# A change to a kernel

A Trainium2 kernel in Tile. Each change is traced through the code before it is run; then its result is given, and at the end why.

## The inputs

From the reference program:

~~~python
D_MODEL = 1024
BATCH = 1
SEQ = 512
DEPTH = 1
GRID_W = 64
CTX_LEN = 256
N_ADA = 6
DIFF_HEADS = 8
DIFF_DH = 64
Q_W = 2 * DIFF_HEADS * DIFF_DH
K_W = 2 * DIFF_HEADS * DIFF_DH
V_W = DIFF_HEADS * 2 * DIFF_DH
ATTN_OUT = V_W
Q_BLK = 128
ROPE_BASE = 10000.0
SGU_CHUNK = 128
SGU_GROUPS = 8
SGU_W = 1024
SGU_GROUP_W = SGU_W // SGU_GROUPS
Z_W = 2 * SGU_W
GATE_W = 2 * D_MODEL
IN_W = Q_W + K_W + V_W + Z_W + GATE_W
PEER_HEADS = 8
PEER_N_KEYS = 128
PEER_N_EXPERTS = PEER_N_KEYS * PEER_N_KEYS
PEER_TOPK = 16
PEER_PK_DIM = 128
PEER_Q_DIM = 2 * PEER_PK_DIM
PEER_BLK = 128
RMS_EPS = 1e-6
kernel_name = 'hybrid_diffattn_sgu_peer_dit_layer'
_drawn_inputs = setup_inputs
def setup_inputs(seed: int = 0) -> dict:
    key = jax.random.key(seed)
    ks = jax.random.split(key, 28)
    D = D_MODEL
    def nrm(k, shape, scale):
        return jax.random.normal(k, shape, jnp.float32) * scale
    return {
        'x': nrm(ks[0], (BATCH, SEQ, D), 1.0),
        'c': nrm(ks[1], (BATCH, D), 1.0),
        'ctx': nrm(ks[2], (BATCH, CTX_LEN, D), 1.0),
        'c_ctx': nrm(ks[3], (D,), 1.0),
        'w_ada': nrm(ks[4], (DEPTH, D, N_ADA * D), 0.2 * D ** -0.5),
        'b_ada': nrm(ks[5], (DEPTH, N_ADA * D), 0.02),
        'g_pre_mix': 1.0 + nrm(ks[6], (DEPTH, D), 0.02),
        'g_post_mix': 1.0 + nrm(ks[7], (DEPTH, D), 0.02),
        'g_pre_ffn': 1.0 + nrm(ks[8], (DEPTH, D), 0.02),
        'g_post_ffn': 1.0 + nrm(ks[9], (DEPTH, D), 0.02),
        'w_in': nrm(ks[10], (DEPTH, D, IN_W), D ** -0.5),
        'b_gate': nrm(ks[11], (DEPTH, GATE_W), 0.02),
        'lambda_q1': nrm(ks[12], (DEPTH, DIFF_DH), 0.1),
        'lambda_k1': nrm(ks[13], (DEPTH, DIFF_DH), 0.1),
        'lambda_q2': nrm(ks[14], (DEPTH, DIFF_DH), 0.1),
        'lambda_k2': nrm(ks[15], (DEPTH, DIFF_DH), 0.1),
        'subln_g': 1.0 + nrm(ks[16], (DEPTH, 2 * DIFF_DH), 0.02),
        'sgu_ln_g': 1.0 + nrm(ks[17], (DEPTH, SGU_W), 0.02),
        'sgu_ln_b': nrm(ks[18], (DEPTH, SGU_W), 0.02),
        'sgu_w': nrm(ks[19], (DEPTH, SGU_GROUPS, SGU_CHUNK, SGU_CHUNK), SGU_CHUNK ** -0.5),
        'sgu_b': 1.0 + nrm(ks[20], (DEPTH, SGU_GROUPS, SGU_CHUNK), 0.02),
        'w_branch_attn': nrm(ks[21], (DEPTH, ATTN_OUT, D), ATTN_OUT ** -0.5),
        'w_branch_sgu': nrm(ks[22], (DEPTH, SGU_W, D), SGU_W ** -0.5),
        'w_out': nrm(ks[23], (DEPTH, D, D), D ** -0.5),
        'peer_w_query': nrm(ks[24], (DEPTH, D, PEER_HEADS * PEER_Q_DIM), D ** -0.5),
        'peer_sub_keys': nrm(ks[25], (DEPTH, 2, PEER_N_KEYS, PEER_PK_DIM), PEER_PK_DIM ** -0.5),
        'peer_u': nrm(ks[26], (DEPTH, PEER_N_EXPERTS, D), D ** -0.5),
        'peer_v': nrm(ks[27], (DEPTH, PEER_N_EXPERTS, D), D ** -0.5),
    }
def setup_inputs(seed=0):
    import zlib
    import numpy as np
    out = dict(_drawn_inputs(seed))
    spreads = {}
    factors = {'g_pre_mix': 6.108,
     'g_post_mix': 7.556,
     'g_pre_ffn': 2.878,
     'g_post_ffn': 8.0,
     'b_gate': 8.0,
     'lambda_q1': 4.827,
     'lambda_k1': 2.951,
     'lambda_q2': 8.0,
     'lambda_k2': 4.675,
     'subln_g': 8.0,
     'sgu_ln_g': 8.0,
     'sgu_ln_b': 8.0,
     'sgu_b': 8.0}
    for name, (base, spread) in spreads.items():
        noise = np.random.default_rng([zlib.crc32(name.encode()), seed]).standard_normal(out[name].shape)
        drawn = base * np.exp(spread * noise) if base else spread * noise
        out[name] = __import__('jax').numpy.asarray(drawn.astype(out[name].dtype))
    for name, factor in factors.items():
        out[name] = (out[name] * factor).astype(out[name].dtype)
    return out
~~~

## The kernel

This version passes the check below. Parts that the changes do not touch are left out, as marked.

~~~python
import math
from collections import deque
from contextlib import ExitStack
import numpy as np
import concourse.bacc as bacc
import concourse.bass as bass
import concourse.tile as tile
from concourse import mybir
from concourse.bass_utils import run_bass_kernel_spmd
from concourse.masks import make_identity
F32 = mybir.dt.float32
F32R = mybir.dt.float32r
BF16 = mybir.dt.bfloat16
I32 = mybir.dt.int32
U32 = mybir.dt.uint32
AF = mybir.ActivationFunctionType
ALU = mybir.AluOpType
AX = mybir.AxisListType
PSUM = bass.MemoryType.PSUM
DRAM = bass.MemoryType.DRAM
P = 128
D = 1024
T = 512
NX = 256
NC_ = 8
NT = 4
GRID_W = 64
TOPK = 16
NH = 8
EPS = 1e-6
LAM_INIT = 0.8 - 0.6 * math.exp(0.0)
NEG = -3.0e38
C_GPM, C_GPOM, C_GPF, C_GPOF, C_ADA, C_GATE, C_SUB = 0, 8, 16, 24, 32, 80, 96
N_COLS = 97
R_C, R_CC, R_LNG, R_LNB, R_SB, R_LAM = 0, 1024, 2048, 3072, 4096, 5120
N_ROWS = 5376
IDX_V, IDX_K, IDX_Q, IDX_ZU, IDX_ZV = 0, 8, 16, 24, 32
IDX_GS, IDX_BS, IDX_GA, IDX_BA, IDX_OUT, IDX_QRY = 40, 48, 56, 64, 72, 80
N_W = 96
NA = 1
NB = NT - NA
TB = NB * P
AHEAD = 3
GCH = 8
NBLK = 128
SPILL = 74
def body(ctx, nc, tc, a, out):
    cp = ctx.enter_context(tc.tile_pool(name="cp", bufs=1))
    sm = ctx.enter_context(tc.tile_pool(name="sm", bufs=4))
    dp = ctx.enter_context(tc.tile_pool(name="dp", bufs=1, space=DRAM))
    wp = ctx.enter_context(tc.tile_pool(name="wp", bufs=3))
    fs = ctx.enter_context(ExitStack())
    fp = fs.enter_context(tc.tile_pool(name="fp", bufs=1))
    hs = ExitStack()
    hp_ = hs.enter_context(tc.tile_pool(name="hp", bufs=1))
    ident = cp.tile([P, P], F32, name="ident")
    make_identity(nc, ident)
    ones = cp.tile([P, P], F32, name="ones")
    nc.vector.memset(ones, 1.0)
    mhalf = cp.tile([P, 1], F32, name="mhalf")
    nc.vector.memset(mhalf, -0.5)
    cols = cp.tile([P, N_COLS], F32, name="cols")
    nc.sync.dma_start(cols, a["cols"])
    xnew_d = dp.tile([NT, P, D], F32, name="xnew_d")
    gS_d = dp.tile([SPILL, P, TB], F32, name="gS_d")
    G_d = dp.tile([NBLK // GCH, P, TB, GCH], F32, name="G_d")
    def rsqrt(o, x, scale, eps):
        n = o.shape[-1]
        nc.vector.tensor_scalar(o, x, scale, eps, op0=ALU.mult, op1=ALU.add)
        nc.gpsimd.tensor_tensor(o, o, mhalf.to_broadcast([P, n]), op=ALU.pow)
    def bcast_row(dst, off, n):
        nc.sync.dma_start(dst, a["rows"][:, off:off + n].to_broadcast([P, n]))
    U_START, U_QRY = (2, 0), ((1, 3), (1, 3))
    n_ahead = SPILL + AHEAD
    LAST = (4, 5, 6, 7, 0, 1, 2, 3)
    def plan():
        for kind in ("w", "w2"):
            for i in range(8):
                yield kind, IDX_V + i
        for j in range(NH):
            yield "w", IDX_Q + j
            yield "w", IDX_K + j
            if j:
                yield "w", IDX_ZU + j - 1
        yield "w", IDX_ZU + 7
        for n in range(5):
            yield "w", IDX_GS + n
        for i in range(8):
            yield "w", IDX_ZV + i
        for n in range(5, 8):
            yield "w", IDX_GS + n
        for n in range(4):
            yield "w", IDX_GA + n
        for n in range(8):
            yield "a", 16 + 2 * n
            yield "w", IDX_BS + n
            yield "a", 17 + 2 * n
        for n in range(4, 8):
            yield "w", IDX_GA + n
        for i, n in enumerate(LAST):
            yield "a", 32 + 2 * i
            yield "w", IDX_BA + n
            yield "a", 33 + 2 * i
        for i in range(8):
            yield "w", IDX_OUT + i
        us = iter(range(n_ahead))
        for k, kind in enumerate(("q", "w")):
            for _ in range(U_START[k]):
                yield "u", next(us)
            for i in range(16):
                yield kind, IDX_QRY + i
                if i % 4 in U_QRY[k]:
                    yield "u", next(us)
        for b in us:
            yield "u", b
        for b in range(NBLK):
            if b >= SPILL and b + AHEAD < NBLK:
                yield "u", b + AHEAD
            yield "v", b
    order = list(plan())
    place = {k: i for i, k in enumerate(order)}
    assert len(place) == len(order)
    on_pool = ({("u", b) for b in range(3, NBLK)} | {("v", b) for b in range(SPILL)} | {("w", IDX_V + i) for i in (1, 2, 3, 5, 6, 7)}
               | {("w", IDX_K + i) for i in range(16)} | {("w", IDX_QRY + i) for i in range(16)} | {("q", IDX_QRY + i) for i in range(0, 16, 2)})
    dest, ready, raws = {}, {}, {}
    RAWS, SPLITS = 4, 3
    state = {"load": 0, "split": 0}
    def w_load(i):
        kind, n = order[i]
        src = {"w": lambda: a["w"][n], "w2": lambda: a["w"][n], "q": lambda: a["w"][n], "a": lambda: a["wada"][n], "u": lambda: a["uT"][n],
               "v": lambda: a["uv"][n * P:(n + 1) * P, D:]}[kind]()
        r = wp.tile([P, D], F32, name="w_raw", tag="w_raw", bufs=RAWS)
        nc.sync.dma_start(r, src)
        raws[i] = r
    def w_split(i):
        r = raws.pop(i)
        if order[i][0] == "a":
            ready[i] = r
            return
        if order[i] in dest:
            hi, lo = dest[order[i]]
        else:
            hi = wp.tile([P, D], F32R, name="w_hi", tag="w_hi", bufs=3)
            lo = wp.tile([P, D], F32R, name="w_lo", tag="w_lo", bufs=3)
        nc.scalar.activation(hi, r, AF.Copy)
        eng = nc.gpsimd if order[i] in on_pool else nc.vector
        eng.tensor_tensor(lo, r, hi.bitcast(F32), op=ALU.subtract)
        ready[i] = (hi, lo)
    def w_ahead(loads, splits):
        while state["load"] < min(loads, len(order)):
            w_load(state["load"])
            state["load"] += 1
        while state["split"] < min(splits, len(order)):
            w_split(state["split"])
            state["split"] += 1
    def w_get(kind, n, splits=SPLITS):
        i = place[kind, n]
        w_ahead(i + RAWS, i + splits)
        return ready.pop(i)
    def mm3(ps, lh, ll, rh, rl, first, last):
        nc.tensor.matmul(ps, lh, rh, start=first, stop=False)
        nc.tensor.matmul(ps, lh, rl, start=False, stop=False)
        nc.tensor.matmul(ps, ll, rh, start=False, stop=last)
    hT = [hp_.tile([P, NC_, T], F32R, name=f"hT{k}") for k in range(2)]
    vnat = fp.tile([P, 6, D], F32, name="vnat", tag="big_a")
    zu_d = dp.tile([8, P, T], F32, name="zu_d")
    gs_d = dp.tile([5, P, T], F32, name="gs_d")
    ga_d = dp.tile([4, P, T], F32, name="ga_d")
    rc_d = dp.tile([1, NX], F32, name="rc_d")
    rows_d = dp.tile([4, D], F32, name="rows_d")
    mod = cp.tile([P, 2, 48], F32, name="mod")
    sil = [fp.tile([P, D], F32, name="sil0")]
    att = ExitStack()
    ap_ = att.enter_context(tc.tile_pool(name="attn1", bufs=1))
    hcT = [ap_.tile([P, NC_, NX], F32R, name=f"hcT{k}") for k in range(2)]
    ET = mybir.EngineType
    by_hand = {ET.Pool, ET.DVE, ET.Activation, ET.PE}
    with tc.manual_schedule(engines=by_hand), tc.tile_pool(name="st0", bufs=1) as s0, tc.tile_pool(name="st0w", bufs=4) as s0w:
        xT = s0.tile([P, NC_, T], F32, name="xT")
        cT = s0.tile([P, NC_, NX], F32, name="cT")
        for c in range(0, NC_, 2):
            nc.sync.dma_start(xT[:, c:c + 2], a["xT"][:, c:c + 2])
        sil.append(s0.tile([P, D], F32, name="sil1"))
        bcast_row(sil[0], R_C, D)
        sca = s0.tile([P, 2, 8], F32, name="sca")
        rb = [s0.tile([P, n], F32, name=f"rb{n}") for n in (T, NX)]
        ws, cn = {}, []
        def ada_load(c):
            for i in (8 + c, c):
                ws[i] = s0w.tile([P, D], F32, name="ada_w", bufs=8)
                nc.sync.dma_start(ws[i], a["wada"][i])
        ada_load(0)
        w_ahead(1, 0)
        ada_load(1)
        with tc.tile_pool(name="ps0", bufs=1, space=PSUM) as ps0:
            ssq = s0.tile([P, T], F32, name="ssq")
            for c in range(NC_):
                if c == 0:
                    nc.scalar.activation(ssq, xT[:, 0], AF.Square)
                    continue
                sq = s0w.tile([P, T], F32, name="sq", bufs=2)
                nc.scalar.activation(sq, xT[:, c], AF.Square)
                nc.vector.tensor_tensor(ssq, ssq, sq, op=ALU.add)
            pss = ps0.tile([P, NT], F32, name="pss")
            for i in range(NT):
                nc.tensor.matmul(pss[:, i:i + 1], ssq[:, i * P:i * P + P], ones[:, 0:1], start=True, stop=True)
            nc.scalar.activation(sil[0], sil[0], AF.Silu)
            rx = s0.tile([P, NT], F32, name="rx")
            nc.vector.tensor_scalar(rx, pss, 1.0 / D, EPS, op0=ALU.mult, op1=ALU.add)
            nc.gpsimd.tensor_tensor(rx, rx, mhalf.to_broadcast([P, NT]), op=ALU.pow)
            pr = ps0.tile([P, T], F32, name="prb")
            for i in range(NT):
                nc.tensor.matmul(pr[:, i * P:i * P + P], rx[:, i:i + 1].to_broadcast([P, P]), ident, start=True, stop=True)
            nc.scalar.activation(rb[0], pr, AF.Copy)
        def ctx_norm():
            rc = s0.tile([P, 2], F32, name="rc")
            for i in range(2):
                nc.scalar.activation(cn[i], cn[i], AF.Square, accum_out=rc[:, i:i + 1])
            rsqrt(rc, rc, 1.0 / D, EPS)
            nc.sync.dma_start(rc_d.rearrange("o (i p) -> p (o i)", p=P), rc)
            nc.sync.dma_start(rb[1], rc_d.to_broadcast([P, NX]))
            nc.scalar.activation(sil[1], sil[1], AF.Silu)
        def dots(c, k):
            for i in (8 + c, c):
                junk = s0w.tile([P, D], BF16, name="ada_j", bufs=1)
                nc.vector.scalar_tensor_tensor(junk, ws[i], 1.0, sil[k], op0=ALU.mult, op1=ALU.mult,
                                               accum_out=mod[:, k, i:i + 1])
            both = mod[:, k, c:16:8]
            nc.vector.tensor_tensor(both, both, cols[:, C_ADA + c:C_ADA + 16:8], op=ALU.add)
            nc.vector.scalar_tensor_tensor(sca[:, k, c:c + 1], mod[:, k, 8 + c:9 + c], 1.0, cols[:, C_GPM + c:C_GPM + c + 1],
                                           op0=ALU.add, op1=ALU.mult)
        def norm(c, k):
            nc.gpsimd.tensor_tensor((xT, cT)[k][:, c], (xT, cT)[k][:, c], rb[k], op=ALU.mult)
        def modulate(c, k):
            src, dst = ((xT, hT), (cT, hcT))[k]
            nc.scalar.activation(src[:, c], src[:, c], AF.Identity, bias=mod[:, k, c:c + 1], scale=sca[:, k, c:c + 1])
            nc.scalar.activation(dst[0][:, c], src[:, c], AF.Copy)
            nc.gpsimd.tensor_tensor(dst[1][:, c], src[:, c], dst[0][:, c].bitcast(F32), op=ALU.subtract)
        with tc.tile_pool(name="psv", bufs=1, space=PSUM) as psv:
            def v_part(kind, src, tiles, row0, ahead):
                pv = [psv.tile([P, 512], F32, name=f"pv{i}") for i in range(2 * tiles)]
                for c in range(NC_):
                    ahead(c)
                    wh, wl = w_get(kind, IDX_V + c)
                    for half in range(2):
                        r = slice(half * 512, half * 512 + 512)
                        for i in range(tiles):
# ... lines 248 to 250 left out
                            if c == NC_ - 1:
                                d = vnat[:, row0 + i, r]
                                if i % 2:
                                    nc.scalar.activation(d, p, AF.Copy)
                                else:
                                    nc.vector.tensor_copy(d, p)
            def ahead_x(c):
                if c == 0:
                    norm(0, 0)
                    dots(0, 0)
                    modulate(0, 0)
                    w_ahead(3, 1)
                    norm(1, 0)
                    bcast_row(sil[1], R_CC, D)
# ... lines 265 to 267 left out
                if c + 2 < NC_:
                    ada_load(c + 2)
                w_ahead(c + 4, 0)
                if c == 0:
                    nc.sync.dma_start(cT, a["ctxT"])
# ... lines 273 to 284 left out
                if c >= 1:
                    dots(c - 1, 1)
                w_ahead(c + 4, c + 3)
            def ahead_ctx(c):
                if c == 0:
                    norm(NC_ - 2, 1)
                    norm(NC_ - 1, 1)
                    modulate(NC_ - 3, 1)
                    modulate(NC_ - 2, 1)
                    dots(NC_ - 1, 1)
                    modulate(NC_ - 1, 1)
            v_part("w", hT, NT, 0, ahead_x)
            v_part("w2", hcT, 2, NT, ahead_ctx)
    onat = fp.tile([P, NT, D], F32, name="onat", tag="big_b")
    with att, tc.tile_pool(name="at1", bufs=1) as a1, tc.tile_pool(name="at2", bufs=2) as a2, \
            tc.tile_pool(name="pss", bufs=1, space=PSUM) as pss, \
            tc.tile_pool(name="psp", bufs=2, space=PSUM) as psp, tc.tile_pool(name="psb", bufs=1, space=PSUM) as psb:
        lamr = a1.tile([P, 256], F32, name="lamr")
        bcast_row(lamr, R_LAM, 256)
        ld = a1.tile([P, 64], F32, name="ld")
        le = a1.tile([P, 2], F32, name="le")
# ... lines 306 to 309 left out
        nlam = a1.tile([P, 1], F32, name="nlam")
        nc.vector.tensor_tensor(nlam, le[:, 1:2], le[:, 0:1], op=ALU.subtract)
        nc.vector.tensor_scalar_add(nlam, nlam, -LAM_INIT)
        ropeC = a1.tile([P, T], F32, name="ropeC")
        nc.sync.dma_start(ropeC, a["rope"][0])
        ropeS = a1.tile([P, T], F32, name="ropeS")
        nc.sync.dma_start(ropeS, a["rope"][1])
        ENG_QR = nc.gpsimd
        ENG_KR = nc.vector
        ENG_QL = nc.gpsimd
        ENG_KL = nc.vector
# ... lines 321 to 323 left out
        def hi_lo(hi, lo, src, eng=nc.vector):
            nc.scalar.activation(hi, src, AF.Copy)
            eng.tensor_tensor(lo, src, hi.bitcast(F32), op=ALU.subtract)
        def proj(j):
            ks[j] = a2.tile([P, 2, 2, T + NX], F32R, name="ks")
            for part in (2, 0, 1):
                if part != 1:
                    wh, wl = w_get("w", (IDX_K, None, IDX_Q)[part] + j)
                src, n = (hcT, NX) if part == 1 else (hT, T)
                ps = psp.tile([P, 512], F32, name="ps_proj")
                for c in range(NC_):
# ... lines 335 to 342 left out
                raw = a2.tile([P, T], F32, name="rp_raw")
                nc.scalar.activation(raw, ps, AF.Copy)
                sw = a2.tile([P, T], F32, name="rp_sw", bufs=1)
                nc.vector.stream_shuffle(sw, raw, [(k + 16) % 32 for k in range(32)])
                (ENG_QR if part else ENG_KR).tensor_tensor(raw, raw, ropeC, op=ALU.mult)
                nc.vector.tensor_tensor(sw, sw, ropeS, op=ALU.mult)
                nc.vector.tensor_tensor(raw, raw, sw, op=ALU.add)
                raws_[j, part] = raw
                yield n / T
        def parts(j, part, ps):
# ... lines 353 to 363 left out
            qs[j] = a2.tile([P, 2, T], F32R, name="qs")
            ql = a2.tile([P, T], F32R, name="ql", bufs=1)
# ... lines 366 to 369 left out
        def plain(w, dst):
            wh, wl = w_get("w", w)
            ps = psp.tile([P, 512], F32, name="ps_proj")
            for c in range(NC_):
                w = slice(c * P, c * P + P)
                mm3(ps, wh[:, w], wl[:, w], hT[0][:, c], hT[1][:, c], c == 0, c == NC_ - 1)
            o = a2.tile([P, T], F32, name="plain")
            nc.scalar.activation(o, ps, AF.Copy)
            nc.sync.dma_start(dst, o)
        plains = [(IDX_ZU + g, zu_d[g]) for g in range(8)] + [(IDX_GS + n, gs_d[n]) for n in range(5)]
        def scores(j, t):
            ps = pss.tile([P, 2, T + NX], F32, name="ps_s")
# ... lines 382 to 387 left out
            mx = sm.tile([P, 2], F32, name="mx")
            nc.vector.reduce_max(mx, ps, axis=AX.X)
            nc.vector.tensor_scalar_mul(mx, mx, -0.125)
            E = a2.tile([P, 2, T + NX], F32, name="E")
            z = sm.tile([P, 2], F32, name="z", bufs=10)
# ... lines 393 to 395 left out
            rz = sm.tile([P, 2], F32, name="rz", bufs=10)
            nc.vector.reciprocal(rz, z)
            w = sm.tile([P, 1], F32, name="wz")
# ... lines 399 to 402 left out
        def av_t(j, t, E, rz):
            pt = psb.tile([P, 6, P], F32, name="ps_t", bufs=1)
            for k in range(6):
                nc.tensor.transpose(pt[:, k], E[:, 0, k * P:k * P + P], ident)
            aT = a2.tile([P, 6, P], F32, name="aT")
            nc.scalar.activation(aT[:, 0:3], pt[:, 0:3], AF.Copy)
            nc.vector.tensor_copy(aT[:, 3:6], pt[:, 3:6])
            return j, t, aT, rz
        def av(j, t, aT, rz):
            if t == 0:
                st["o"] = psb.tile([P, NT, P], F32, name="ps_o", bufs=1)
                st["ss"] = sm.tile([P, NT], F32, name="o_ss", bufs=2)
                st["rz"] = sm.tile([P, NT], F32, name="o_rz", bufs=2)
# ... lines 416 to 419 left out
            junk = a2.tile([P, P], F32, name="o_j")
            nc.scalar.activation(junk, po[:, t], AF.Square, scale=rz[:, 0:1], accum_out=st["ss"][:, t:t + 1])
            if t == NT - 1:
                r = sm.tile([P, NT], F32, name="o_r", bufs=2)
# ... lines 424 to 432 left out
        AV_AT = 1.4
        PER = 6.6
        prev = None
        for j in range(NH):
            units = proj(j + 1) if j + 1 < NH else iter(())
            for t in range(NT):
                cur = (j, t) + scores(j, t)
# ... lines 440 to 461 left out
    mg = [fp.tile([P, NC_, T], F32R, name="mg0", tag="big_a"), None]
    with tc.tile_pool(name="sg1", bufs=1) as s1, tc.tile_pool(name="sg2", bufs=2) as s2:
        vln = s1.tile([P, NT, D], F32, name="vln", tag="x16")
        lng = s1.tile([P, D], F32, name="lng")
        lnb = s1.tile([P, D], F32, name="lnb")
        sgb = s1.tile([P, 8, P], F32, name="sgb")
        wsT = s1.tile([P, 8, P], F32, name="wsT")
        big = [s1.tile([P, NC_, T], F32R, name=f"sT{k}", tag=f"big{k}") for k in range(2)]
        with tc.tile_pool(name="pz", bufs=1, space=PSUM) as pzp, tc.tile_pool(name="pu", bufs=2, space=PSUM) as pu:
            us = {}
            def z_u(g):
                us[g] = s2.tile([P, T], F32, name="u_g", bufs=3)
                nc.sync.dma_start(us[g], zu_d[g])
                nc.scalar.activation(us[g], us[g], AF.Gelu)
            LN_POOL = 0
            ZU = 2
            zs = s1.tile([P, NT, 2], F32, name="zs")
            for half in range(2):
                pz = [pzp.tile([P, 512], F32, name=f"pz{t}") for t in range(NT)]
# ... lines 481 to 499 left out
            for t in range(NT):
                v = vln[:, t]
                s = sm.tile([P, 1], F32, name="ln_s")
                nc.vector.tensor_tensor(s, zs[:, t, 0:1], zs[:, t, 1:2], op=ALU.add)
                nc.vector.tensor_scalar_mul(s, s, -1.0 / D)
                junk = s2.tile([P, D], BF16, name="ln_j", bufs=1)
                ss = sm.tile([P, 1], F32, name="ln_ss")
                nc.scalar.activation(junk, v, AF.Square, bias=s, accum_out=ss)
                rsqrt(ss, ss, 1.0 / D, 1e-5)
                nc.vector.tensor_scalar(v, v, s, ss, op0=ALU.add, op1=ALU.mult)
                (nc.gpsimd if t < LN_POOL else nc.vector).tensor_tensor(v, v, lng, op=ALU.mult)
                nc.vector.tensor_tensor(v, v, lnb, op=ALU.add)
            gates = {}
            def product(w, src, name):
                wh, wl = w_get("w", w)
                pg = pu.tile([P, T], F32, name=name)
                for c in range(NC_):
                    w = slice(c * P, c * P + P)
                    mm3(pg, wh[:, w], wl[:, w], src[0][:, c], src[1][:, c], c == 0, c == NC_ - 1)
                return pg
            def gate_logits(k, n, away=None):
                pg = product((IDX_GS, IDX_GA)[k] + n, hT, "ps_g")
                g = gates[k, n] = s2.tile([P, T], F32, name="gate", bufs=6)
                nc.scalar.activation(g, pg, AF.Copy)
                if away is not None:
                    nc.sync.dma_start(away, gates.pop((k, n)))
            def gate(k, n, away):
                if (k, n) not in gates:
                    gates[k, n] = s2.tile([P, T], F32, name="gate", bufs=6)
                    nc.sync.dma_start(gates[k, n], away[n])
                b = C_GATE + 8 * (1 - k) + n
                nc.scalar.activation(gates[k, n], gates[k, n], AF.Sigmoid, bias=cols[:, b:b + 1])
                return gates.pop((k, n))
            def mix(g):
                u = us.pop(g)
                pm = pu.tile([P, NT, P], F32, name="ps_m")
                for t in range(NT):
                    nc.tensor.matmul(pm[:, t], vln[:, t, g * P:g * P + P], wsT[:, g], start=True, stop=True)
                m = s2.tile([P, NT, P], F32, name="m_g", bufs=1)
                nc.vector.tensor_tensor(m, pm, sgb[:, g:g + 1].to_broadcast([P, NT, P]), op=ALU.add)
                mf = m.rearrange("p a b -> p (a b)")
                nc.vector.tensor_tensor(mf, mf, u, op=ALU.mult)
                nc.scalar.activation(big[0][:, g], mf, AF.Copy)
                nc.vector.tensor_tensor(big[1][:, g], mf, big[0][:, g].bitcast(F32), op=ALU.subtract)
            for n in range(5, 8):
                gate_logits(0, n)
            for g in range(8):
                mix(g)
                if g + ZU < 8:
                    z_u(g + ZU)
                if g % 2:
                    gate_logits(1, g // 2, ga_d[g // 2])
            msgu = s1.tile([P, NC_, T], F32, name="msgu", tag="x16")
            def ada_late(i):
                w = w_get("a", i)
                junk = s2.tile([P, D], BF16, name="ln_j", bufs=1)
                nc.vector.scalar_tensor_tensor(junk, w, 1.0, sil[0], op0=ALU.mult, op1=ALU.mult,
                                               accum_out=mod[:, 0, i:i + 1])
            for n in range(8):
                ada_late(16 + 2 * n)
                g = gate(0, n, gs_d)
                py = product(IDX_BS + n, big, "ps_m")
                nc.vector.tensor_tensor(msgu[:, n], py, g, op=ALU.mult)
                ada_late(17 + 2 * n)
            oT = [s1.tile([P, NC_, T], F32R, name=f"oT{k}", tag=f"big{k}") for k in range(2)]
            subg = s1.tile([P, 1], F32, name="subg")
            nc.vector.tensor_scalar_mul(subg, cols[:, C_SUB:C_SUB + 1], 1.0 - LAM_INIT)
            for j in range(NH):
                po = pu.tile([P, T], F32, name="ps_ot", tag="ps_m")
                for t in range(NT):
                    nc.tensor.transpose(po[:, t * P:t * P + P], onat[:, t, j * P:j * P + P], ident)
                nc.scalar.activation(oT[0][:, j], po, AF.Copy, scale=subg)
                nc.vector.scalar_tensor_tensor(oT[1][:, j], po, subg, oT[0][:, j].bitcast(F32),
                                               op0=ALU.mult, op1=ALU.subtract)
                if j % 2:
                    gate_logits(1, 4 + j // 2)
            mg[1] = fp.tile([P, NC_, T], F32R, name="mg1", tag="big_b")
            for i, n in enumerate(LAST):
                ada_late(32 + 2 * i)
                g = gate(1, n, ga_d)
                py = product(IDX_BA + n, oT, "ps_m")
                ada_late(33 + 2 * i)
                nc.vector.tensor_tensor(g, py, g, op=ALU.mult)
                nc.vector.tensor_tensor(g, g, msgu[:, n], op=ALU.add)
                nc.scalar.activation(mg[0][:, n], g, AF.Copy)
                nc.vector.tensor_tensor(mg[1][:, n], g, mg[0][:, n].bitcast(F32), op=ALU.subtract)
            m = mod[:, 0]
            nc.vector.tensor_tensor(m[:, 16:], m[:, 16:], cols[:, C_ADA + 16:C_ADA + 48], op=ALU.add)
            nc.vector.tensor_tensor(m[:, 16:24], m[:, 16:24], cols[:, C_GPOM:C_GPOM + 8], op=ALU.mult)
            nc.vector.scalar_tensor_tensor(m[:, 32:40], m[:, 32:40], 1.0, cols[:, C_GPF:C_GPF + 8],
                                           op0=ALU.add, op1=ALU.mult)
            nc.vector.tensor_tensor(m[:, 40:48], m[:, 40:48], cols[:, C_GPOF:C_GPOF + 8], op=ALU.mult)
            pm = pu.tile([32, P], F32, name="pm_rows", tag="ps_m")
            nc.tensor.transpose(pm, m[:, 16:48], ident)
            mrow = s2.tile([32, P], F32, name="mrow", bufs=1)
            nc.scalar.activation(mrow, pm, AF.Copy)
            nc.sync.dma_start(rows_d.rearrange("k (c p) -> (k c) p", p=P), mrow)
    hs.close()
    late = ctx.enter_context(tc.tile_pool(name="late", bufs=1, side="right"))
    h2B = [late.tile([P, NC_, TB], F32R, name=f"h2B{k}") for k in range(2)]
    h2A = [late.tile([P, D], F32, name=f"h2A{t}") for t in range(NA)]
    eidx = late.tile([P, NA, P], I32, name="eidx")
    gate = late.tile([P, NT, P], F32, name="gate")
    psu = ctx.enter_context(tc.tile_pool(name="psu", bufs=2, space=PSUM))
    ctx.enter_context(tc.manual_schedule(engines=by_hand))
    with tc.tile_pool(name="o1", bufs=1) as o1, tc.tile_pool(name="o2", bufs=2) as o2:
        rowt = {}
        for i, k in enumerate(("gg1", "sh2", "gsc2")):
            t = o1.tile([P, D], F32, name=f"row_{k}")
            nc.sync.dma_start(t, rows_d[i:i + 1].to_broadcast([P, D]))
            rowt[k] = t
        RING = 2
        for c in range(RING, NC_):
            dest["w", IDX_OUT + c] = [o1.tile([P, D], F32R, name=f"wo{c}{k}") for k in range(2)]
        with tc.tile_pool(name="py", bufs=1, space=PSUM) as pyp:
            y, xt, yn, ss = {}, {}, {}, {}
            wo = []
            def product_y(c, tiles):
                wh, wl = wo[c]
                for t in tiles:
                    q = slice(t * P, t * P + P)
                    for half in range(2):
                        r = slice(half * 512, half * 512 + 512)
                        mm3(y[t][:, r], mg[0][:, c, q], mg[1][:, c, q], wh[:, r], wl[:, r], c == 0, c == NC_ - 1)
            def norm_y(t):
                xt[t] = o2.tile([P, D], F32, name="x_nat")
                nc.sync.dma_start(xt[t], a["x"][t])
                yn[t] = o2.tile([P, D], F32, name="yn", bufs=NB) if t < NB else h2A[t - NB]
                r1 = sm.tile([P, 1], F32, name="r1")
                nc.scalar.activation(yn[t], y[t], AF.Square, accum_out=r1)
                rsqrt(r1, r1, 1.0 / D, EPS)
                nc.vector.scalar_tensor_tensor(yn[t], y.pop(t), r1, rowt["gg1"], op0=ALU.mult, op1=ALU.mult)
            def x_new(t):
                nc.vector.tensor_tensor(xt[t], xt[t], yn[t], op=ALU.add)
                nc.sync.dma_start(xnew_d[t], xt[t])
                ss[t] = sm.tile([P, 1], F32, name="ss2")
                nc.scalar.activation(yn[t], xt[t], AF.Square, accum_out=ss[t])
                rsqrt(ss[t], ss[t], 1.0 / D, EPS)
            def norm_h2(t):
                nc.vector.scalar_tensor_tensor(yn[t], xt[t], ss[t], rowt["gsc2"], op0=ALU.mult, op1=ALU.mult)
                nc.vector.tensor_tensor(yn[t], yn[t], rowt["sh2"], op=ALU.add)
            def turn_h2(t):
                pt = pyp.tile([P, NC_, P], F32, name="ps_h2t", tag="py1" if t < 2 else "py2")
                for c in range(NC_):
                    nc.tensor.transpose(pt[:, c], yn[t][:, c * P:c * P + P], ident)
                q = slice(t * P, t * P + P)
                nc.scalar.activation(h2B[0][:, :, q], pt, AF.Copy)
                nc.vector.tensor_tensor(h2B[1][:, :, q], pt, h2B[0][:, :, q].bitcast(F32), op=ALU.subtract)
            for t in range(2):
                y[t] = pyp.tile([P, D], F32, name=f"py{t}")
            for c in range(NC_):
                wo.append(w_get("w", IDX_OUT + c, 2 if c == NC_ - 1 else SPLITS))
                product_y(c, range(2))
            for t in range(2):
                norm_y(t)
                x_new(t)
            for t in range(2, NT):
                y[t] = pyp.tile([P, D], F32, name="py2" if t == 2 else "py3", tag=f"py{2 if t == 2 else 0}")
                for c in range(NC_):
                    product_y(c, [t])
                if t == 2:
                    norm_h2(0)
                    norm_h2(1)
                    norm_y(2)
                    x_new(2)
                    norm_h2(2)
            for t in range(NB):
                turn_h2(t)
            norm_y(NT - 1)
            x_new(NT - 1)
            norm_h2(NT - 1)
    fs.close()
    ring = ctx.enter_context(tc.tile_pool(name="ring", bufs=AHEAD + 2))
    ge = ctx.enter_context(tc.tile_pool(name="ge", bufs=1))
    acc = [ge.tile([P, D], F32, name=f"acc{t}") for t in range(NA)]
    def u_pass(b):
        wh, wl = w_get("u", b)
        ps = psu.tile([P, TB], F32, name="ps_u")
        for c in range(NC_):
            w = slice(c * P, c * P + P)
            mm3(ps, wh[:, w], wl[:, w], h2B[0][:, c], h2B[1][:, c], c == 0, c == NC_ - 1)
        g = ring.tile([P, TB], F32, name="gS")
        nc.scalar.activation(g, ps, AF.Gelu)
        if b < SPILL:
            nc.sync.dma_start(gS_d[b], g)
            return None
        return g
    def gelu_back(b):
        if gS[b] is None:
            gS[b] = ring.tile([P, TB], F32, name="gS")
            nc.sync.dma_start(gS[b], gS_d[b])
    LEAD = 3
    ADV_Q = (2.2, 4.4)
    PICKS_G, PICKS_V = 0.2, 0.26
    RESERVE = 0
    UA = 1
    UB = 1
    G_TO = 42
    G_FROM = 12
    steps = [(t, k) for t in range(NB, NT) for k in range(P)]
    n_steps = len(steps)
    coming, pend = [], [None]
    def fetch(t, k):
        g = ge.tile([P, 2 * D], F32, name="uv", bufs=LEAD + 2)
        nc.gpsimd.indirect_dma_start(out=g, out_offset=None, in_=a["uv"],
                                     in_offset=bass.IndirectOffsetOnAxis(ap=eidx[:, t - NB, k:k + 1], axis=0))
        return t, k, g
    def activate(t, k, g):
        act = sm.tile([P, 1], F32, name="act")
        junk = ge.tile([P, D], BF16, name="dj")
        nc.vector.scalar_tensor_tensor(junk, g[:, :D], 1.0, h2A[t - NB], op0=ALU.mult, op1=ALU.mult, accum_out=act)
        nc.scalar.activation(act, act, AF.Gelu)
        nc.vector.tensor_tensor(act, act, gate[:, t, k:k + 1], op=ALU.mult)
        return t, k, g, act
    def accumulate(t, k, g, act):
        if k == 0:
            nc.vector.tensor_scalar_mul(acc[t - NB], g[:, D:], act)
        else:
            nc.vector.scalar_tensor_tensor(acc[t - NB], g[:, D:], act, acc[t - NB], op0=ALU.mult, op1=ALU.add)
    def gather_step():
        if pend[0] is not None:
            accumulate(*pend[0])
            pend[0] = None
        if len(coming) == LEAD or (coming and not steps):
            pend[0] = activate(*coming.pop(0))
        if steps:
            coming.append(fetch(*steps.pop(0)))
    def gather_to(share):
        while steps and n_steps - len(steps) < n_steps * share:
            gather_step()
    gS = {}
    with tc.tile_pool(name="k1", bufs=1, side="right") as k1:
        iota_i = k1.tile([P, P], I32, name="iota_i")
        nc.gpsimd.iota(iota_i, pattern=[[1, P]], base=0, channel_multiplier=0)
        iota = k1.tile([P, P], F32, name="iota")
        nc.vector.tensor_copy(iota, iota_i)
        iota16 = iota[:, :TOPK]
        keysT = k1.tile([P, 2, P], F32, name="keysT")
        nc.sync.dma_start(keysT, a["keysT"])
        val = [k1.tile([P, 16, TOPK], F32, name=f"val{t}") for t in range(NT)]
        idx = [k1.tile([P, 16, TOPK], U32, name=f"idx{t}") for t in range(NT)]
        rq = [k1.tile([P, 16], F32, name=f"rq{t}") for t in range(NT)]
        S = {}
        def top16(v, ix, src, n):
            rp = k1.tile([P, P], F32, name="rp", bufs=2)
            nc.vector.max(v[:, 0:8], src)
            nc.vector.match_replace(rp[:, :n], v[:, 0:8], src, NEG)
            nc.vector.max(v[:, 8:16], rp[:, :n])
            nc.vector.max_index(ix[:, 0:8], v[:, 0:8], src)
            nc.vector.max_index(ix[:, 8:16], v[:, 8:16], rp[:, :n])
        def sides(n, t):
            s = S.pop((n, t))
            for i in range(4):
                top16(val[t][:, n * 4 + i], idx[t][:, n * 4 + i], s[:, i], P)
                yield 1.1
        def merge(t, pool, ef):
            v = val[t].rearrange("p (h s) k -> p h s k", s=2)
            nc.vector.tensor_tensor(val[t], val[t], rq[t].unsqueeze(2).to_broadcast([P, 16, TOPK]), op=ALU.mult)
            cand = k1.tile([P, NH, 112], F32, name="cand")
            for lo, n0, n1, o in ((0, 4, 16, 0), (4, 12, 4, 64)):
                nc.vector.tensor_tensor(
                    cand[:, :, o:o + n0 * n1].rearrange("p h (i j) -> p h i j", j=n1),
                    v[:, :, 0, lo:lo + n0].unsqueeze(3).to_broadcast([P, NH, n0, n1]),
                    v[:, :, 1, 0:n1].unsqueeze(2).to_broadcast([P, NH, n0, n1]), op=ALU.add)
            yield 1.5
            best = k1.tile([P, NH, TOPK], F32, name="best")
            pos = k1.tile([P, NH, TOPK], U32, name="pos")
# ... lines 767 to 771 left out
            ij = k1.tile([P, 2, NH, TOPK], F32, name="ij")
            t0 = k1.tile([P, NH, TOPK], U32, name="t0")
            t1 = k1.tile([P, NH, TOPK], F32, name="t1")
# ... lines 775 to 784 left out
            idxf = k1.tile([P, 16, TOPK], F32, name="idxf")
# ... lines 786 to 788 left out
            for p in range(2):
                for hh in range(0, NH, 4):
                    eq = pool.tile([P, 4, TOPK, TOPK], F32, name="eq", bufs=1)
# ... lines 792 to 798 left out
                if p == 0:
                    z = sm.tile([P, NH], F32, name="gz")
# ... lines 801 to 804 left out
            if t >= NB:
                e = k1.tile([P, NH, TOPK], F32, name="e")
# ... lines 807 to 810 left out
        def next_u():
            if nu[0] < n_ahead:
                gS[nu[0]] = u_pass(nu[0])
                nu[0] += 1
        efs, done = {}, set()
        todo = deque(), deque()
        def rest(t):
            efs[t] = k1.tile([P, 2, NH, TOPK], F32, name="ef", bufs=2)
            yield from merge(t, k1, efs[t])
            done.add(t)
        def advance(us):
            while us > 0 and any(todo):
                q = todo[0] or todo[1]
                d = next(q[0], None)
                if d is None:
                    q.popleft()
                else:
                    us -= d
            return any(todo)
        with tc.tile_pool(name="pq", bufs=1, space=PSUM) as pq, \
                tc.tile_pool(name="kq", bufs=2, side="right") as k2:
            for _ in range(U_START[0]):
                next_u()
            hA = [[k2.tile([P, NC_, P], F32R, name=f"hA{t}{k}", bufs=1) for k in range(2)] for t in range(NA)]
            for t in range(NA):
                for half in range(2):
                    pT = pq.tile([P, 4, P], F32, name="ps_qT")
# ... lines 838 to 843 left out
            def h2T(k, c, t):
                return h2B[k][:, c, t * P:t * P + P] if t < NB else hA[t - NB][k][:, c]
            def scores_of(n, qn, tiles):
                ready_q = None
                for t in tiles + [None]:
                    if ready_q is not None:
                        u, qT = ready_q
                        psc = pq.tile([P, 4, P], F32, name="ps_sc")
                        for i in range(4):
                            nc.tensor.matmul(psc[:, i], qT[:, i], keysT[:, i % 2], start=True, stop=True)
                        S[n, u] = k1.tile([P, 4, P], F32, name="S", bufs=6)
# ... lines 855 to 858 left out
                    if t is not None:
                        pT = pq.tile([P, 4, P], F32, name="ps_qT")
                        for i in range(4):
                            nc.tensor.transpose(pT[:, i], qn[t][:, i], ident)
                        qT = k2.tile([P, 4, P], F32, name="qT")
                        nc.scalar.activation(qT, pT, AF.Copy)
                        ready_q = t, qT
                        for i in range(4):
                            junk = k2.tile([P, P], F32, name=f"qj{i % 2}", bufs=1)
# ... lines 868 to 874 left out
            for k, (kind, tiles) in enumerate((("q", [NB, 0]), ("w", [1, 2]))):
                for n in range(4):
                    ps = {t: pq.tile([P, 512], F32, name=f"ps_q{i}{n % 2}") for i, t in enumerate(tiles)}
# ... lines 878 to 889 left out
                    for t in tiles:
                        qn[t] = k2.tile([P, 4, P], F32, name="qn", bufs=4)
# ... lines 892 to 896 left out
        with tc.tile_pool(name="pg", bufs=3, space=PSUM) as pgp, tc.tile_pool(name="k2", bufs=2, side="right") as k2:
            stg = {}
            pks, oas, obs = {}, {}, {}
            def picks_of(t):
                while t not in pks:
                    while t not in done:
                        advance(1.0)
                    ef = efs.pop(t)
                    pt = pgp.tile([P, 3, P], F32, name="ps_pk", bufs=1)
                    for k in range(2):
                        nc.tensor.transpose(pt[:, k], ef[:, k].rearrange("p h k -> p (h k)"), ident)
                    nc.tensor.transpose(pt[:, 2], gate[:, t], ident)
                    pks[t] = k2.tile([P, 3, P], F32, name="pk")
                    nc.scalar.activation(pks[t], pt, AF.Copy)
                return pks[t]
            def one_hots_a(t, o, part):
                if part == 0:
                    pk = picks_of(t)
                    oas[t, o] = k2.tile([P, 8, P], F32, name="oh_a", bufs=3)
                    nc.gpsimd.tensor_tensor(oas[t, o], pk[:, 1, o * 8:o * 8 + 8].unsqueeze(2).to_broadcast([P, 8, P]),
                                            iota.unsqueeze(1).to_broadcast([P, 8, P]), op=ALU.subtract)
                else:
                    oa = oas[t, o]
                    nc.scalar.activation(oa, oa, AF.Square)
                    nc.scalar.activation(oa, oa, AF.Relu, scale=-1.0, bias=ones[:, 0:1])
            def one_hots_b(t, o):
                t0 = o * 8
                pk = picks_of(t)
                ob = obs[t, o] = k2.tile([P, 8, P], F32, name="oh_b")
                for i in range(8):
                    nc.vector.tensor_scalar(ob[:, i], iota, pk[:, 0, t0 + i:t0 + i + 1], pk[:, 2, t0 + i:t0 + i + 1],
                                            op0=ALU.is_equal, op1=ALU.mult)
            def gate_matrix(t, o):
                oa, ob = oas.pop((t, o)), obs.pop((t, o))
                if o % 2 == 0:
                    stg[0] = k2.tile([P, NBLK // GCH, 16, GCH], F32, name="stg")
                for q in range(2):
                    pG = pgp.tile([P, 4, P], F32, name="ps_G")
# ... lines 935 to 956 left out
            for i, (t, o) in enumerate(batches):
# ... lines 958 to 967 left out
                if i >= G_FROM:
                    gather_to(PICKS_G * (i + 1 - G_FROM) / (G_TO - G_FROM) if i < G_TO else 0)
            advance(1000.0)
            while nu[0] < n_ahead:
                next_u()
    with tc.tile_pool(name="e1", bufs=2, side="right") as e1, \
            tc.tile_pool(name="po", bufs=1, space=PSUM) as pop:
        gg2 = e1.tile([P, D], F32, name="gg2", bufs=1)
        def finish(t, src, xn):
            ss = sm.tile([P, 2], F32, name="ss3")
            junk = e1.tile([P, D], BF16, name="dj2", bufs=1)
# ... lines 979 to 981 left out
            r = sm.tile([P, 1], F32, name="r3")
            nc.vector.tensor_tensor(r, ss[:, 0:1], ss[:, 1:2], op=ALU.add)
            rsqrt(r, r, 1.0 / D, EPS)
            o = e1.tile([P, D], F32, name="fin")
# ... lines 986 to 989 left out
        def x_back(t):
            xn = e1.tile([P, D], F32, name="xne", bufs=NT)
            nc.sync.dma_start(xn, xnew_d[t])
            return xn
        po = [pop.tile([P, D], F32, name=f"po{t}") for t in range(NB)]
        Gc = {}
        def g_load(c):
            if c < NBLK // GCH:
                Gc[c] = e1.tile([P, TB, GCH], F32, name="Gc")
                nc.sync.dma_start(Gc[c], G_d[c])
        def a_parts(b):
            at = e1.tile([P, TB], F32, name="at")
            nc.vector.tensor_tensor(at, gS.pop(b), Gc[b // GCH][:, :, b % GCH], op=ALU.mult)
            ah = e1.tile([P, TB], F32R, name="ah", bufs=3)
            nc.scalar.activation(ah, at, AF.Copy)
            al = e1.tile([P, TB], F32R, name="al", bufs=3)
            nc.vector.tensor_tensor(al, at, ah.bitcast(F32), op=ALU.subtract)
            return ah, al
        def v_pass(b, wh, wl, ah, al, ts, halves=range(2)):
            for t in ts:
                q = slice(t * P, t * P + P)
                for half in halves:
                    r = slice(half * 512, half * 512 + 512)
                    mm3(po[t][:, r], ah[:, q], al[:, q], wh[:, r], wl[:, r], b == 0, b == NBLK - 1)
        TAIL, tail = 2, []
        for b in range(NBLK):
            if b >= SPILL and b + AHEAD < NBLK:
                gS[b + AHEAD] = u_pass(b + AHEAD)
            if b == 0:
                gelu_back(0)
                g_load(0)
                parts = a_parts(0)
            if b + 2 < NBLK:
                gelu_back(b + 2)
            nxt = None
            if b + 1 < NBLK:
                if (b + 1) % GCH == 0:
                    g_load((b + 1) // GCH)
# ... lines 1028 to 1031 left out
            parts = nxt
            if b == NBLK // 2:
                nc.sync.dma_start(gg2, rows_d[3:4].to_broadcast([P, D]))
            if b < NBLK - TAIL:
                v_pass(b, *w_get("v", b), ah, al, range(NB))
            else:
                tail.append((b, *w_get("v", b), ah, al))
            if b < SPILL:
                gather_to(PICKS_G + PICKS_V * (b - 3) / (SPILL - 4))
            else:
                gather_to(PICKS_G + PICKS_V + (1 - PICKS_G - PICKS_V) * (b + 1 - SPILL) / (NBLK - SPILL - 7))
            if not steps:
                gather_step()
# ... lines 1045 to 1054 left out
def rope_tables():
# ... lines 1056 to 1060 left out
    for p in range(P):
        pos = rows if (p % 64) < 32 else cols
        ang = (pos * inv[p % 16]).astype(f)
        tab[0, p] = np.cos(ang)
        s = np.sin(ang)
        tab[1, p] = -s if (p % 32) < 16 else s
    return tab
def kernel(x, c, ctx, c_ctx, w_ada, b_ada, g_pre_mix, g_post_mix, g_pre_ffn, g_post_ffn,
# ... lines 1069 to 1071 left out
    A = np.asarray
    x, ctx = A(x)[0], A(ctx)[0]
    w_in, w_out = A(w_in)[0], A(w_out)[0]
    def col(v):
        return A(v).reshape(-1, P).T
    def coltiles(w):
        n = w.shape[1] // P
        return w.reshape(8, P, n, P).transpose(2, 1, 0, 3).reshape(n, P, D)
    def rowhalves(w):
        n = w.shape[1] // 512
        return w.reshape(4, 2, P, n, 512).transpose(3, 0, 2, 1, 4).reshape(4 * n, P, D)
# ... lines 1083 to 1088 left out
    ins = {
# ... lines 1090 to 1101 left out
        "keysT": A(peer_sub_keys)[0].transpose(2, 0, 1),
        "uT": A(peer_u)[0].reshape(NBLK, P, NC_, P).transpose(0, 3, 2, 1).reshape(NBLK, P, D),
        "uv": np.concatenate([A(peer_u)[0], A(peer_v)[0]], axis=1),
    }
    nc = bacc.Bacc("TRN2", target_bir_lowering=False, num_devices=1)
    arrays, aps = {}, {}
    for name, arr in ins.items():
        arr = np.ascontiguousarray(arr)
        arrays["in_" + name] = arr
        aps[name] = nc.dram_tensor("in_" + name, arr.shape, mybir.dt.from_np(arr.dtype), kind="ExternalInput").ap()
    o = nc.dram_tensor("out_0", (NT, P, D), F32, kind="ExternalOutput").ap()
# ... lines 1113 to 1117 left out
~~~

## The check

Each version is built for the chip and then run in the instruction-level simulator with its race detector on. The run must end, and the outputs must be finite and agree with the reference within bounds. A version can fail by a data race, a semaphore race, a deadlock, NaN or inf, wrong values, a read of memory that it has not written, or a refusal by the build. The simulator fills memory that was never written with NaN and refuses most reads of bytes that still belong to an earlier tile. Tile gives a tile its slot at its first write; tiles of one tag take their slots in the order in which the code first writes them, while other ready work may be reordered; a deadlock over slots is found when the kernel is built.

## Change 1, to the kernel above

~~~diff
--- before.py
+++ after.py
@@ -120,7 +120,7 @@
     order = list(plan())
     place = {k: i for i, k in enumerate(order)}
     assert len(place) == len(order)
-    on_pool = ({("u", b) for b in range(3, NBLK)} | {("v", b) for b in range(SPILL)} | {("w", IDX_V + i) for i in (1, 2, 3, 5, 6, 7)}
+    on_pool = ({("u", b) for b in range(1, NBLK)} | {("v", b) for b in range(SPILL)} | {("w", IDX_V + i) for i in (1, 2, 3, 5, 6, 7)}
                | {("w", IDX_K + i) for i in range(16)} | {("w", IDX_QRY + i) for i in range(16)} | {("q", IDX_QRY + i) for i in range(0, 16, 2)})
     dest, ready, raws = {}, {}, {}
     RAWS, SPLITS = 4, 3
@@ -639,7 +639,7 @@
                 nc.vector.scalar_tensor_tensor(yn[t], xt[t], ss[t], rowt["gsc2"], op0=ALU.mult, op1=ALU.mult)
                 nc.vector.tensor_tensor(yn[t], yn[t], rowt["sh2"], op=ALU.add)
             def turn_h2(t):
-                pt = pyp.tile([P, NC_, P], F32, name="ps_h2t", tag="py1" if t < 2 else "py2")
+                pt = pyp.tile([P, NC_, P], F32, name="ps_h2t", tag=f"py{1 + t % 2}")
                 for c in range(NC_):
                     nc.tensor.transpose(pt[:, c], yn[t][:, c * P:c * P + P], ident)
                 q = slice(t * P, t * P + P)
@@ -663,6 +663,7 @@
                     norm_y(2)
                     x_new(2)
                     norm_h2(2)
+            w_ahead(place["u", 1] + RAWS, place["u", 1] + 2)
             for t in range(NB):
                 turn_h2(t)
             norm_y(NT - 1)
~~~

### Trace

1. The diff, hunk by hunk.
 - `on_pool` gains ("u", 1) and ("u", 2): the `lo` subtraction of these two splits moves from VectorE to GpSimd.
 - `turn_h2` changes the PSUM tag of `ps_h2t`: t=0,1,2 used py1, py1, py2 and now use py1, py2, py1. The shape [P, 8, 128] F32 stays.
 - A `w_ahead(place["u", 1] + RAWS, place["u", 1] + 2)` is added after the product loop. It touches tags w_raw (4 slots), w_hi and w_lo (3 each).

2. `on_pool`, operands. `eng.tensor_tensor(lo, r, hi.bitcast(F32), op=ALU.subtract)` reads w_raw and w_hi and writes w_lo, all SBUF. The Trainium skill's PSUM page bars GpSimd from PSUM only, and no operand is there. u3 onwards use the same F32/F32R form. Each of the eight cores handles its own 16 partitions, and `hi` comes from ScalarE through a semaphore that Tile makes.

3. Indices. Let O be `place["w", IDX_OUT+7]`. In `plan`, U_START[0] = 2 gives u0 = O+1, u1 = O+2. The q loop then gives q0 = O+3, q1 = O+4, u2 = O+5 (i=1 is in U_QRY), q2 = O+6.

4. State before the new call. `w_get` of OUT+6 (index O-1) splits up to a count of O+2, so u0 is split. `w_get` of OUT+7 with splits=2 gives loads O+4 and splits O+2: raws O+2 and O+3 are pending. The new call asks for loads O+6 and splits O+4.

5. Does the raw ring overflow? Loads run first in `w_ahead`. Index O+4 takes the slot of raw O (OUT+7) and O+5 that of raw O+1 (u0). Both were read by splits already emitted. Pending raws are O+2..O+5, exactly four; then u1 and q0 are split. No load waits on a later split.

6. Does the hi/lo ring wait on a later reader? OUT+2..OUT+7 are in `dest`, so the ring holds OUT+0, OUT+1, u0. The "a" entries take no ring slot. The split of u1 reuses OUT+0's slot and q0's reuses OUT+1's. Their last readers are `product_y(0, [3])` and `product_y(1, [3])`. The call is dedented out of `for t in range(2, NT)`, so both readers stand before it. Had it stood inside the t == 2 branch, the matmuls of t=3 would follow; the line placement rules that out.

7. In-order queues under `manual_schedule`. ScalarE: the `hi` of u1 waits for PE at t=3, c=0. PE for t=3 waits for slot py0, freed by `norm_y(0)`, for `mg` and for the split weights, all emitted earlier. GpSimd: the lo parts of u1 and q0 (even q entries are on Pool) follow the rsqrt powers of `x_new(2)`, whose inputs need only y[2]. The powers for `norm_y(3)` come later and feed nothing before them. Every edge points backwards.

8. Afterwards. `w_get("u", 0)` asks for loads O+5 and splits O+4: nothing to do. `w_get("u", 1)` asks for O+6 and O+5: q1 is split into u0's slot, after `u_pass(0)`'s matmuls. `w_get("q", IDX_QRY)` (index O+3) asks for loads O+7, splits O+6: u2 takes u1's slot, after `u_pass(1)`. A middle trip, index i, again has pending splits within three of i. From the q phase on, the counts are the old ones. `scores_of` is partly unseen, but the printed order of `next_u` and `plan` is unchanged.

9. PSUM tags. y[0], y[1], y[2], y[3] use py0, py1, py2, py0; each is 4 KiB, two banks. With two one-bank `ps_u` tiles that is 8 banks, unchanged.
 - t=0 in py1: y[1] was last read in `norm_y(1)`, emitted before.
 - t=1 in py2: y[2] was last read in `norm_y(2)`, emitted in the t == 2 branch, before the turns.
 - t=2 in py1: follows the copy and subtraction of t=0.
 y[3] in py0 still awaits `norm_y(NT - 1)`, and no turn takes py0.

10. Can PE collide with a reader? Transposes of t=1 write py2 while ScalarE or VectorE reads py1: other banks. For t=2, the slot release makes PE wait for both readers of t=0. The reads of `yn[0..2]` follow `norm_h2(0)`, `norm_h2(1)` and `norm_h2(2)`, and `yn` has NB = 3 buffers, so none is overwritten.

11. Weighing. No value changes: the same subtraction on another engine, the same transposes in other banks, splits made earlier. The riskiest new access is u1's write into OUT+0's ring slot; `product_y(c, [t])` for t=3, standing before the new line, closes it. The forecast is a pass.

Verdict before the run: it passes the check (chance of passing: 95 in 100).

### Result

The version passed the check.

## Why change 1 passed

A near version deadlocked:

~~~text
DeadlockException: Deadlock detected!
Tile w_hi_5633 (needed by I-5635, InstActivation from kernel.py::145) is waiting for a slot of tag 'w_hi' (without tag= or offset=, a tile's tag is its name) of pool 'wp' (bufs=3); all of that tag's slots are held by w_hi_5439, w_hi_5625, w_hi_5629.
Tile ps_h2t_5652 (needed by I-5653, InstMatmult from kernel.py::644) is waiting for a slot of tag 'py1' of pool 'py' (bufs=1); all of that tag's slots are held by ps_h2t_5641.
[cut]
~~~

From that version to this one:

~~~diff
--- before.py
+++ after.py
@@ -640,5 +640,5 @@
                 nc.vector.tensor_tensor(yn[t], yn[t], rowt["sh2"], op=ALU.add)
             def turn_h2(t):
-                pt = pyp.tile([P, NC_, P], F32, name="ps_h2t", tag="py1" if t < 2 else "py2")
+                pt = pyp.tile([P, NC_, P], F32, name="ps_h2t", tag=f"py{1 + t % 2}")
                 for c in range(NC_):
                     nc.tensor.transpose(pt[:, c], yn[t][:, c * P:c * P + P], ident)
@@ -664,5 +664,5 @@
                     x_new(2)
                     norm_h2(2)
-            w_ahead(place["u", 2] + RAWS, place["u", 2] + 1)
+            w_ahead(place["u", 1] + RAWS, place["u", 1] + 2)
             for t in range(NB):
                 turn_h2(t)
~~~

The riskiest point is how far the new call splits ahead. `w_hi` and `w_lo` have three slots each, and before the call they hold OUT+0, OUT+1 and u0, since OUT+2 to OUT+7 use `dest`. With O as the index of OUT+7, `place["u", 1] + 2` is O+4, so only u1 and q0 are split. They take the slots of OUT+0 and OUT+1, whose last readers, `product_y(c, [t])` at t=3, already stand in the code.

The near version passed `place["u", 2] + 1`, which is O+6: it also split q1 and u2. q1 needs the slot of u0, whose reader `u_pass(0)` comes later in the code. The message fits: `w_hi_5633` is likely q1, and the holders `w_hi_5439`, `w_hi_5625`, `w_hi_5629` likely u0, u1, q0. Its `InstActivation` blocks ScalarE's hand-ordered queue, so the copy that would free `ps_h2t_5641` in py1 likely sits behind it, and `ps_h2t_5652` waits too.

The new tags move that second wait from t=1 to t=2; they would not free u0's slot (not run). The rule, from the code and message: a ring write must not precede, in a fixed engine order, work that its slot's last reader needs.

On a chip. No chip run of this version is shown, and a pass in the simulator leaves that open.

The trace in hindsight. The forecast was right. Step 6 decided it: it names the ring's three holders, and the last readers of the two slots reused. Step 8 places the q1 split after `u_pass(0)`, which is the order that the near version broke. Step 7 has one loose claim, "whose inputs need only y[2]": the power in `x_new(2)` takes `ss[2]`, which depends on `xt[2]` and `rowt["gg1"]` as well; those loads stand earlier, so the finding stays. The other counts hold on recount: splits O+4, loads O+6, four pending raws before the two splits, eight PSUM banks. The pass bears out the queue-order finding of step 7 for the build. Step 8 noted that `scores_of` is partly unseen, but did not rest on it.

To carry over. When weight splits are moved ahead of their use under a manual schedule, count the ring slots and check that the last reader of each reused slot already stands before the new call. Convert the call's bound to the exact list of entries it splits.
